# A change to a kernel

A Trainium2 kernel in Tile. Each change is traced through the code before it is run; then its result is given, and at the end why.

## The inputs

From the reference program:

~~~python
D_MODEL = 1024
BATCH = 1
SEQ = 2048
DEPTH = 2
N_A_LAYERS = DEPTH // 2
N_B_LAYERS = DEPTH - N_A_LAYERS
EPS = 1e-6
CHUNK = 128
A_WIDTH = 2 * D_MODEL
A_GROUP_WIDTH = 256
A_GROUPS = A_WIDTH // A_GROUP_WIDTH
HEAD_DIM = 128
DILATED_GROUPS = ((128, 1), (512, 4), (2048, 16))
N_GROUPS = len(DILATED_GROUPS)
Q_HEADS_PER_GROUP = D_MODEL // HEAD_DIM
KV_HEADS_PER_GROUP = 2
Q_PER_KV = Q_HEADS_PER_GROUP // KV_HEADS_PER_GROUP
N_Q_HEADS = N_GROUPS * Q_HEADS_PER_GROUP
N_KV_HEADS = N_GROUPS * KV_HEADS_PER_GROUP
B_WIDTH = Q_HEADS_PER_GROUP * HEAD_DIM
BAND = 128
kernel_name = "yoco_gmlp_dilated_hybrid"
_drawn_inputs = setup_inputs
def setup_inputs(seed: int = 0) -> dict:
    key = jax.random.key(seed)
    ks = jax.random.split(key, 24)
    nrm = lambda k, shape, sc: jax.random.normal(k, shape, jnp.float32) * sc
    D = D_MODEL
    return {
        "x": nrm(ks[0], (BATCH, SEQ, D), 1.0),
        "c": nrm(ks[1], (BATCH, D), 1.0),
        "a_ada_w": nrm(ks[2], (N_A_LAYERS, D, 3 * D), 0.5 * D ** -0.5),
        "a_ada_b": nrm(ks[3], (N_A_LAYERS, 3 * D), 0.01),
        "a_norm_g": 1.0 + nrm(ks[4], (N_A_LAYERS, D), 0.05),
        "a_w_in": nrm(ks[5], (N_A_LAYERS, D, 3 * A_WIDTH), D ** -0.5),
        "a_sgu_g": 1.0 + nrm(ks[6], (N_A_LAYERS, A_WIDTH), 0.05),
        "a_w_spatial": nrm(ks[7], (N_A_LAYERS, A_GROUPS, CHUNK, CHUNK), 0.5 * CHUNK ** -0.5),
        "a_b_spatial": 1.0 + nrm(ks[8], (N_A_LAYERS, A_GROUPS, CHUNK), 0.01),
        "a_w_out": nrm(ks[9], (N_A_LAYERS, A_WIDTH, D), A_WIDTH ** -0.5),
        "kv_ada_w": nrm(ks[10], (D, 2 * D), 0.5 * D ** -0.5),
        "kv_ada_b": nrm(ks[11], (2 * D,), 0.01),
        "kv_norm_g": 1.0 + nrm(ks[12], (D,), 0.05),
        "w_kv": nrm(ks[13], (D, 2 * N_KV_HEADS * HEAD_DIM), D ** -0.5),
        "k_norm_g": 1.0 + nrm(ks[14], (HEAD_DIM,), 0.05),
        "b_ada_w": nrm(ks[15], (N_B_LAYERS, D, 3 * D), 0.5 * D ** -0.5),
        "b_ada_b": nrm(ks[16], (N_B_LAYERS, 3 * D), 0.01),
        "b_norm_g": 1.0 + nrm(ks[17], (N_B_LAYERS, D), 0.05),
        "b_w_in": nrm(ks[18], (N_B_LAYERS, D, N_Q_HEADS * HEAD_DIM + B_WIDTH), D ** -0.5),
        "b_q_norm_g": 1.0 + nrm(ks[19], (N_B_LAYERS, HEAD_DIM), 0.05),
        "b_w_out": nrm(ks[20], (N_B_LAYERS, B_WIDTH, D), B_WIDTH ** -0.5),
    }
def setup_inputs(seed=0):
    import zlib
    import numpy as np
    out = dict(_drawn_inputs(seed))
    spreads = {}
    factors = {'a_ada_b': 8.0,
     'a_norm_g': 5.043,
     'a_sgu_g': 8.0,
     'a_b_spatial': 8.0,
     'kv_ada_b': 8.0,
     'kv_norm_g': 8.0,
     'k_norm_g': 8.0,
     'b_ada_b': 8.0,
     'b_norm_g': 8.0,
     'b_q_norm_g': 8.0}
    for name, (base, spread) in spreads.items():
        noise = np.random.default_rng([zlib.crc32(name.encode()), seed]).standard_normal(out[name].shape)
        drawn = base * np.exp(spread * noise) if base else spread * noise
        out[name] = __import__('jax').numpy.asarray(drawn.astype(out[name].dtype))
    for name, factor in factors.items():
        out[name] = (out[name] * factor).astype(out[name].dtype)
    return out
~~~

## The kernel

This version passes the check below. Parts that the changes do not touch are left out, as marked.

~~~python
from contextlib import ExitStack
import numpy as np
import concourse.bacc as bacc
import concourse.bass as bass
import concourse.tile as tile
from concourse import mybir
from concourse.bass_utils import run_bass_kernel_spmd
from concourse.masks import make_identity
from concourse._compat import with_exitstack
F32 = mybir.dt.float32
F32R = mybir.dt.float32r
AF = mybir.ActivationFunctionType
ALU = mybir.AluOpType
AX = mybir.AxisListType
P = 128
D = 1024
S = 2048
AW = 2048
NQ = 4
TPQ = 4
QT = TPQ * P
NT = S // P
KT = D // P
EPS = 1e-6
NH = 24
DIL = (1, 4, 16)
BIG = 1.0e30
@with_exitstack
def trunk(ctx, tc, out, x, c, a_ada_w, a_ada_b, a_norm_g, a_w_in, a_sgu_g, a_w_spatial,
          a_b_spatial, a_w_out, kv_ada_w, kv_ada_b, kv_norm_g, w_kv, k_norm_g, b_ada_w,
          b_ada_b, b_norm_g, b_w_in, b_q_norm_g, b_w_out, dbg=None):
    nc = tc.nc
    x = x[0]
    out = out[0]
    a_w_in = a_w_in[0]
    a_w_out = a_w_out[0]
    b_w_in = b_w_in[0]
    b_w_out = b_w_out[0]
    cp = ctx.enter_context(tc.tile_pool(name="cp", bufs=1))
    big = ctx.enter_context(tc.tile_pool(name="big", bufs=6))
    wp = ctx.enter_context(tc.tile_pool(name="wp", bufs=9))
# ... lines 42 to 48 stand in the diff
    ps = ctx.enter_context(tc.tile_pool(name="ps", bufs=4, space=bass.MemoryType.PSUM))
    dp = ctx.enter_context(tc.tile_pool(name="dp", bufs=1, space=bass.MemoryType.DRAM))
    x1d = dp.tile([S, D], F32, name="x1d")
    kvd = dp.tile([S, 3, 512], F32, name="kvd")
    qd = [dp.tile([S, D], F32, name=f"qd{g}") for g in range(3)]
    od = [dp.tile([S, D], F32, name=f"od{g}") for g in range(3)]
    std = [dp.tile([S, 16], F32, name=f"std{g}") for g in range(3)]
    zd = dp.tile([S, D], F32, name="zd")
    gd = dp.tile([2, D], F32, name="gd")
    fillers = []
    def fill(n):
        for _ in range(n):
            if not fillers:
                return
            g = fillers.pop(0)
            try:
                next(g)
                fillers.append(g)
            except StopIteration:
                pass
    rate = [0, 0]
    def tick():
        rate[1] += rate[0]
        n = int(rate[1])
        rate[1] -= n
        fill(n)
    def drain():
        while fillers:
            fill(1)
    def evt(name, dt=F32):
        return ep.tile([P, 512], dt, tag="ev", name=name)
    def pst(name, tag="a"):
        return ps.tile([P, 512], F32, tag=tag, name=name)
    ident = cp.tile([P, P], F32, name="ident")
    make_identity(nc, ident)
    ones = cp.tile([P, 1], F32, name="ones")
    nc.vector.memset(ones, 1.0)
    mhalf = cp.tile([P, 16], F32, name="mhalf")
    nc.vector.memset(mhalf, -0.5)
    vec = evt("vec")
# ... lines 89 to 95 stand in the diff
        n = r.shape[0] // P
        nc.sync.dma_start(vec[o:o + n, 0:P], r.rearrange("(k p) -> k p", p=P))
        off.append(o)
        o += n
    pv = pst("pv")
    nc.tensor.transpose(pv[:, 0:P], vec[:, 0:P], ident)
    cols = cp.tile([P, P], F32, name="cols")
# ... lines 103 to 109 stand in the diff
    dist = cp.tile([P, 256], F32, name="dist")
    nc.gpsimd.iota(dist, pattern=[[-1, 256]], base=P, channel_multiplier=1,
                   allow_small_or_imprecise_dtypes=True)
    nc.gpsimd.affine_select(dist, dist, pattern=[[-1, 256]], compare_op=ALU.is_ge,
# ... lines 114 to 128 stand in the diff
            else:
# ... lines 130 to 146 stand in the diff
        yield from ada_acc(res, w, 2 * D, nm)
        acc = res[0]
        row = xp.tile([1, D], F32, tag="xin", name=f"gr_{nm}")
        nc.sync.dma_start(row, b[:, 2 * D:3 * D])
        for h in range(2):
            pg = pst(f"pg_{nm}{h}")
            nc.tensor.matmul(pg[0:1, :], ones, acc[:, h * 512:(h + 1) * 512], start=True, stop=True)
            nc.vector.tensor_tensor(row[:, h * 512:(h + 1) * 512], pg[0:1, :],
                                    row[:, h * 512:(h + 1) * 512], ALU.add)
        nc.sync.dma_start(gd[i:i + 1, :], row)
    def bcast(src, nm):
        t = bp.tile([P, 512], F32, tag="bc", name=nm)
        nc.sync.dma_start(t, src.broadcast_to([P, 512]))
        return t
    def rstd_of(ssq, n, width, nm):
        t = sp.tile([P, 16], F32, tag="rs", name=nm)
        nc.gpsimd.tensor_scalar(t[:, 0:n], ssq, 1.0 / width, EPS, ALU.mult, ALU.add)
# ... lines 164 to 182 stand in the diff
        nc.tensor.matmul(pt, lh, u[:, 0, :], start=first, stop=False)
        nc.tensor.matmul(pt, lh, u[:, 1, :], start=False, stop=False)
        nc.tensor.matmul(pt, ll, u[:, 0, :], start=False, stop=last)
    def dense(hs, w, n0, nm, evac):
        pts = {}
        for kh, (hh, hl) in enumerate(hs):
            us = wunits(w, kh * KT, n0, f"{nm}_{kh}_")
            for pr in range(2):
                for t in (2 * pr, 2 * pr + 1):
                    if kh == 0:
                        pts[t] = pst(f"pd_{nm}_{t}", "d")
                for k in range(KT):
                    for t in (2 * pr, 2 * pr + 1):
                        sl = slice(t * P, (t + 1) * P)
                        mm3(pts[t], hh[:, k, sl], hl[:, k, sl], us[k],
                            kh == 0 and k == 0, kh == len(hs) - 1 and k == KT - 1)
                for t in (2 * pr, 2 * pr + 1):
# ... lines 200 to 205 stand in the diff
        sq = sp.tile([P, 16], F32, tag="sq", name=f"sq_{nm}")
        for h in range(n):
            j = evt(f"sqj_{nm}{h}")
            nc.scalar.activation(j, src[:, h * 512:(h + 1) * 512], AF.Square,
                                 accum_out=sq[:, h:h + 1])
        if n > 1:
# ... lines 212 to 219 stand in the diff
                    nc.tensor.transpose(pt[:, kk, i * P:(i + 1) * P],
# ... lines 221 to 227 stand in the diff
                                            ALU.mult, ALU.add)
                nc.scalar.activation(hh[:, k2:k2 + 2, tok], h, AF.Copy)
                nc.gpsimd.tensor_tensor(hl[:, k2:k2 + 2, tok], h,
                                        hh[:, k2:k2 + 2, tok].bitcast(F32), ALU.subtract)
# ... lines 232 to 323 stand in the diff
            nc.sync.dma_start(xt, x[(Q * TPQ + t) * P:(Q * TPQ + t + 1) * P, :])
            xts.append(xt)
        hk = (bigr(f"hkh{Q}"), bigr(f"hkl{Q}"))
        hb = (bigr(f"hbh{Q}"), bigr(f"hbl{Q}"))
        for n in range(2):
            gb = bcast(gd[0:1, n * 512:(n + 1) * 512], f"ga{Q}{n}")
            def ev(t, pt, n=n, gb=gb):
                s_ = slice(n * 512, (n + 1) * 512)
                tmp = evt(f"xo{Q}_{n}_{t}")
                nc.vector.tensor_tensor(tmp, pt, gb, ALU.mult)
                nc.gpsimd.tensor_tensor(xts[t][:, s_], xts[t][:, s_], tmp, ALU.add)
                if n == 1:
                    tt = Q * TPQ + t
                    nc.sync.dma_start(x1d[tt * P:(tt + 1) * P, :], xts[t])
                    normalise(xts[t], f"b{tt}")
                    if t % 2 == 1:
                        norm_T(xts[t - 1:t + 1], t // 2, [hk + affk, hb + affb], f"b{Q}_{t}_")
            dense(yT, a_w_out, n * 512, f"o{Q}{n}", ev)
        return hk, hb
    def head_norm_store(pt, nh, nm):
        w = nh * P
        sq = evt(f"hs_{nm}")
        nc.scalar.activation(sq[:, 0:w], pt[:, 0:w], AF.Square)
        s4 = sp.tile([P, 16], F32, tag="sq", name=f"s4_{nm}")
        nc.vector.tensor_reduce(s4[:, 0:nh], sq[:, 0:w].rearrange("p (h d) -> p h d", d=P),
                                AX.X, ALU.add)
        r = rstd_of(s4[:, 0:nh], nh, P, f"hr_{nm}")
        nc.vector.tensor_tensor(sq[:, 0:w].rearrange("p (h d) -> p h d", d=P),
# ... lines 352 to 358 stand in the diff
            return kvd[rows(t), g0:g0 + n // 2, :].rearrange(
                "p g (h two d) -> p g h two d", h=2, two=2)[:, :, :, part, :]
        def ev0(t, pt):
            kt = head_norm_store(pt, 4, f"k0{Q}_{t}").rearrange("p (g h d) -> p g h d", g=2, h=2)
            for g in range(2):
                nc.sync.dma_start(kvs(t, g, 2, 0)[:, 0], kt[:, g])
        def ev1(t, pt):
            kt = head_norm_store(pt, 2, f"k1{Q}_{t}")
            nc.scalar.activation(kt[:, 256:512], pt[:, 256:512], AF.Copy)
            kt = kt.rearrange("p (g h d) -> p g h d", g=2, h=2)
            nc.sync.dma_start(kvs(t, 2, 2, 0)[:, 0], kt[:, 0])
            nc.sync.dma_start(kvs(t, 0, 2, 1)[:, 0], kt[:, 1])
        def ev2(t, pt):
            vt = evt(f"v2{Q}_{t}")
            nc.scalar.activation(vt, pt, AF.Copy)
            vt = vt.rearrange("p (g h d) -> p g h d", g=2, h=2)
            for g in range(2):
                nc.sync.dma_start(kvs(t, 1 + g, 2, 1)[:, 0], vt[:, g])
        for n, ev in enumerate((ev0, ev1, ev2)):
            dense([hk], w_kv, n * 512, f"kv{Q}{n}", ev)
        for n in (4, 5, 2, 3, 0, 1):
            if Q == NQ - 1 and n == 2:
                fillers.append(attend([(2, b) for b in range(16)]))
                rate[0] = 5.4
            def ev(t, pt, n=n):
                qt = head_norm_store(pt, 4, f"q{n}{Q}_{t}")
# ... lines 385 to 390 stand in the diff
                nc.sync.dma_start(zd[rows(t), n * 512:(n + 1) * 512], zt)
            dense([hb], b_w_in, 3 * D + n * 512, f"z{Q}{n}b", ev)
    stat = [cp.tile([P, 16, 16], F32, name=f"stat{g}") for g in range(3)]
    ecnt = [0]
    def blk_rows(t, g, b):
        if g == 0:
            return t[b * P:(b + 1) * P]
        if g == 1:
            n, r = divmod(b, 4)
            v = t.rearrange("(n i r) w -> n r i w", n=4, r=4) if len(t.shape) == 2 else \
                t.rearrange("(n i r) g w -> n r i g w", n=4, r=4)
            return v[n, r]
        v = t.rearrange("(i r) w -> r i w", r=16) if len(t.shape) == 2 else \
            t.rearrange("(i r) g w -> r i g w", r=16)
        return v[b]
    def evac_copy(dst, src):
        ecnt[0] += 1
        if ecnt[0] % 2:
            nc.vector.tensor_copy(dst, src)
        else:
            nc.scalar.activation(dst, src, AF.Copy)
    def geom(g, b):
        prev = None if g == 2 or (g == 0 and b == 0) or (g == 1 and b < 4) else b - (1, 4)[g]
        nk = 1 if prev is None else 2
        return prev, nk, 4 // nk
    def att_kv(g, b):
        prev, nk, _ = geom(g, b)
        kv = xp.tile([P, 2, 512], F32, tag="xin", name=f"kv{g}_{b}")
        if prev is not None:
            nc.sync.dma_start(kv[:, 0, :], blk_rows(kvd, g, prev)[:, g, :])
        nc.sync.dma_start(kv[:, nk - 1, :], blk_rows(kvd, g, b)[:, g, :])
# ... lines 422 to 426 left out
    def att_1(u):
        g, b, kh = u["id"]
        _, nk, _ = geom(g, b)
        if kh == 0:
            pk = pst(f"pk{g}_{b}").rearrange("p (h b j) -> p h b j", h=2, b=2)
            for h in range(2):
                for j in range(nk):
                    nc.tensor.transpose(pk[:, h, j, :], u["kv"][:, j, h, 0, :], ident)
            kT = ap_.tile([P, 2, 2, P], F32, tag="kT", name=f"kT{g}_{b}")
            evac_copy(kT[:, :, 0:nk, :], pk[:, :, 0:nk, :])
            u["kT"] = kT
        pq = pst(f"pq{g}_{b}_{kh}")
        for h in range(4):
            nc.tensor.transpose(pq[:, h * P:(h + 1) * P], u["qt"][:, h * P:(h + 1) * P], ident)
        qT = ap_.tile([P, 512], F32, tag="qT", name=f"qT{g}_{b}_{kh}")
        nc.scalar.activation(qT, pq, AF.Copy, scale=gqk[:, 0:1])
        u["qT"] = qT
    def att_2(u):
        g, b, kh = u["id"]
        _, nk, hp = geom(g, b)
        w = nk * P
        u["pr"] = []
        for c in range(nk):
            psc = pst(f"ps{g}_{b}_{kh}{c}").rearrange("p (h j) -> p h j", h=hp)
            pr = ap_.tile([P, hp, w], F32, tag="pr", name=f"pr{g}_{b}_{kh}{c}")
            c0 = kh * 4 + c * hp
            mneg = stat[g][:, b, c0:c0 + hp]
            lsum = stat[g][:, b, 8 + c0:8 + c0 + hp]
            for i in range(hp):
                h = c * hp + i
                nc.tensor.matmul(psc[:, i, :], u["qT"][:, h * P:(h + 1) * P],
                                 u["kT"][:, kh, 0:nk, :].rearrange("p b j -> p (b j)"),
                                 start=True, stop=True)
                slope = 2.0 ** (-8.0 * (g * 8 + kh * 4 + h + 1) / NH)
                nc.vector.scalar_tensor_tensor(pr[:, i, :], dist[:, 256 - w:256], slope * DIL[g],
                                               psc[:, i, :], ALU.mult, ALU.subtract)
            nc.vector.tensor_reduce(mneg, pr, AX.X, ALU.min)
            for i in range(hp):
                nc.scalar.activation(pr[:, i, :], pr[:, i, :], AF.Exp, bias=mneg[:, i:i + 1],
                                     scale=-1.0, accum_out=lsum[:, i:i + 1])
            u["pr"].append(pr)
    def att_3(u):
        g, b, kh = u["id"]
        _, nk, hp = geom(g, b)
        u["pT"] = []
        for c in range(nk):
            pp = pst(f"pp{g}_{b}_{kh}{c}").rearrange("p (h j q) -> p h j q", h=hp, j=nk)
            for i in range(hp):
                for j in range(nk):
                    nc.tensor.transpose(pp[:, i, j, :], u["pr"][c][:, i, j * P:(j + 1) * P], ident)
            pT = ap_.tile([P, hp, nk, P], F32, tag="pT", name=f"pT{g}_{b}_{kh}{c}")
            evac_copy(pT, pp)
            u["pT"].append(pT)
    def att_4(u):
        g, b, kh = u["id"]
        _, nk, hp = geom(g, b)
        po = pst(f"po{g}_{b}_{kh}")
        for h in range(4):
            for j in range(nk):
                nc.tensor.matmul(po[:, h * P:(h + 1) * P], u["pT"][h // hp][:, h % hp, j, :],
                                 u["kv"][:, j, kh, 1, :], start=j == 0, stop=j == nk - 1)
        ot = evt(f"ot{g}_{b}_{kh}")
        evac_copy(ot, po)
        nc.sync.dma_start(blk_rows(od[g], g, b)[:, kh * 512:(kh + 1) * 512], ot)
    def attend(blocks):
        us = [{"id": (g, b, kh)} for g, b in blocks for kh in range(2)]
        def load(i):
            if i < len(us):
                g, b, kh = us[i]["id"]
                if kh == 0:
                    us[i]["kv"] = us[i + 1]["kv"] = att_kv(g, b)
                us[i]["qt"] = att_q(g, b, kh)
        load(0)
        for i in range(len(us) + 3):
            for k, st in ((3, att_4), (2, att_3), (1, att_2), (0, att_1)):
                if 0 <= i - k < len(us):
                    if k == 0:
                        load(i + 1)
                        if i % 2:
                            us[i]["kT"] = us[i - 1]["kT"]
                    st(us[i - k])
                    yield
    def local_blocks(Q):
        return [(g, b) for b in range(4 * Q, 4 * Q + 4) for g in (0, 1)]
    def finish():
        wo = []
        for n in range(2):
            wh = big.tile([P, KT, 512], F32R, tag="big", name=f"woh{n}")
            wl = big.tile([P, KT, 512], F32R, tag="big", name=f"wol{n}")
            for kk in range(0, KT, 2):
                raw = rp.tile([P, 2, 512], F32, tag="raw", name=f"rawo{n}{kk}")
                nc.sync.dma_start(raw, b_w_out[kk * P:(kk + 2) * P, n * 512:(n + 1) * 512]
                                  .rearrange("(k p) n -> p k n", p=P))
                nc.scalar.activation(wh[:, kk:kk + 2, :], raw, AF.Copy)
                nc.gpsimd.tensor_tensor(wl[:, kk:kk + 2, :], raw,
                                        wh[:, kk:kk + 2, :].bitcast(F32), ALU.subtract)
            wo.append((wh, wl))
        gb = [bcast(gd[1:2, n * 512:(n + 1) * 512], f"gb{n}") for n in range(2)]
        sw = wp.tile([P, 4, 16, 16], F32, tag="w", name="sw")
        st = [sw[:, g] for g in range(3)]
        mn, den = sw[:, 3, :, 0:8], sw[:, 3, :, 8:16]
        def weights(t0, t1):
            for g in range(3):
# ... lines 530 to 532 left out
                elif g == 1:
# ... lines 534 to 536 left out
                elif t0 == 0:
                    nc.sync.dma_start(std[g].rearrange("(i r) c -> i r c", r=16), stat[g])
            ts_ = slice(t0, t1)
# ... lines 540 to 544 left out
            for g in range(3):
                e = st[g][:, ts_, 0:8]
                nc.vector.tensor_tensor(e, m_, e, ALU.subtract)
                nc.scalar.activation(e, e, AF.Exp)
                l = st[g][:, ts_, 8:16]
                nc.vector.tensor_tensor(l, l, e, ALU.mult)
                if g == 0:
                    nc.vector.tensor_copy(d_, l)
                else:
                    nc.vector.tensor_tensor(d_, d_, l, ALU.add)
            nc.vector.reciprocal(d_, d_)
            for g in range(3):
                e = st[g][:, ts_, 0:8]
                nc.vector.tensor_tensor(e, e, d_, ALU.mult)
        weights(0, NT - TPQ)
        fillers.append(attend(local_blocks(NQ - 1)))
        rate[0] = 3.6
        for t in range(NT):
            if t == NT - TPQ - 2:
                drain()
                weights(NT - TPQ, NT)
            rw = slice(t * P, (t + 1) * P)
            og = [wp.tile([P, D], F32, tag="w", name=f"og{t}_{g}") for g in range(3)]
# ... lines 568 to 570 left out
            for h in range(8):
                hs = slice(h * P, (h + 1) * P)
                nc.scalar.activation(y[:, hs], y[:, hs], AF.Copy, scale=st[0][:, t, h:h + 1])
            for g in (1, 2):
                for h in range(8):
                    hs = slice(h * P, (h + 1) * P)
                    nc.vector.scalar_tensor_tensor(y[:, hs], og[g][:, hs], st[g][:, t, h:h + 1],
                                                   y[:, hs], ALU.mult, ALU.add)
            zt = wp.tile([P, D], F32, tag="w", name=f"zt{t}")
            nc.sync.dma_start(zt, zd[rw, :])
            nc.gpsimd.tensor_tensor(y, y, zt, ALU.mult)
            yb = big.tile([P, 2, KT, P], F32R, tag="big", name=f"yb{t}")
            for q in range(2):
                py = pst(f"pyb{t}_{q}").rearrange("p (k t) -> p k t", k=4)
                for kk in range(4):
                    nc.tensor.transpose(py[:, kk, :], y[:, (q * 4 + kk) * P:(q * 4 + kk + 1) * P], ident)
                ks = slice(q * 4, q * 4 + 4)
                nc.scalar.activation(yb[:, 0, ks, :], py, AF.Copy)
                nc.vector.tensor_tensor(yb[:, 1, ks, :], py, yb[:, 0, ks, :].bitcast(F32), ALU.subtract)
            for n in range(2):
                ns = slice(n * 512, (n + 1) * 512)
                xr = evt(f"xr1{t}_{n}")
                nc.sync.dma_start(xr, x1d[rw, ns])
                pt = pst(f"pf{t}_{n}", "d")
                wh, wl = wo[n]
                for k in range(KT):
                    nc.tensor.matmul(pt, yb[:, 0, k, :], wh[:, k, :], start=k == 0, stop=False)
                    nc.tensor.matmul(pt, yb[:, 0, k, :], wl[:, k, :], start=False, stop=False)
                    nc.tensor.matmul(pt, yb[:, 1, k, :], wh[:, k, :], start=False, stop=k == KT - 1)
                o_ = evt(f"of{t}_{n}")
                nc.vector.tensor_tensor(o_, pt, gb[n], ALU.mult)
                nc.gpsimd.tensor_tensor(o_, o_, xr, ALU.add)
                nc.sync.dma_start(out[rw, ns], o_)
# ... lines 604 to 631 stand in the diff
        "a_b_spatial", "a_w_out", "kv_ada_w", "kv_ada_b", "kv_norm_g", "w_kv", "k_norm_g",
        "b_ada_w", "b_ada_b", "b_norm_g", "b_w_in", "b_q_norm_g", "b_w_out")
_OUTS = (((1, S, D), np.float32),)
def kernel(**inputs):
    arrays = {f"in_{n}_dram": np.asarray(inputs[n]) for n in _INS}
    nc = bacc.Bacc("TRN2", target_bir_lowering=False, num_devices=1)
    ins = [nc.dram_tensor(f"in_{n}_dram", np.asarray(inputs[n]).shape,
                          mybir.dt.from_np(np.asarray(inputs[n]).dtype),
                          kind="ExternalInput").ap() for n in _INS]
    outs = [nc.dram_tensor(f"out_{i}_dram", shape, mybir.dt.from_np(np.dtype(dt)),
                           kind="ExternalOutput").ap() for i, (shape, dt) in enumerate(_OUTS)]
    with tile.TileContext(nc) as tc:
        trunk(tc, outs[0], *ins)
    r = run_bass_kernel_spmd(nc, [arrays], core_ids=[0])
    return r.results[0]["out_0_dram"]
~~~

## The check

Each version is built for the chip and then run in the instruction-level simulator with its race detector on. The run must end, and the outputs must be finite and agree with the reference within bounds. A version can fail by a data race, a semaphore race, a deadlock, NaN or inf, wrong values, a read of memory that it has not written, or a refusal by the build. The simulator fills memory that was never written with NaN and refuses most reads of bytes that still belong to an earlier tile. Tile gives a tile its slot at its first write; tiles of one tag take their slots in the order in which the code first writes them, while other ready work may be reordered; a deadlock over slots is found when the kernel is built.

## Change 1, to the kernel above

~~~diff
--- before.py
+++ after.py
@@ -42,7 +42,6 @@
     rp = ctx.enter_context(tc.tile_pool(name="rp", bufs=2))
     xp = ctx.enter_context(tc.tile_pool(name="xp", bufs=4))
     ep = ctx.enter_context(tc.tile_pool(name="ep", bufs=4))
-    vp = ctx.enter_context(tc.tile_pool(name="vp", bufs=1))
     bp = ctx.enter_context(tc.tile_pool(name="bp", bufs=2))
     sp = ctx.enter_context(tc.tile_pool(name="sp", bufs=4))
     ap_ = ctx.enter_context(tc.tile_pool(name="ap", bufs=2))
@@ -89,7 +88,7 @@
     nc.vector.memset(vec[:, 0:P], 0.0)
     rows = [c[0], a_norm_g[0], kv_norm_g, b_norm_g[0],
             a_ada_b[0, 0:2 * D], kv_ada_b, b_ada_b[0, 0:2 * D],
-            a_b_spatial[0].rearrange("g t -> (g t)"), k_norm_g, b_q_norm_g[0]]
+            a_sgu_g[0], k_norm_g, b_q_norm_g[0]]
     off = []
     o = 0
     for r in rows:
@@ -103,7 +102,10 @@
     nc.vector.tensor_copy(cols, pv[:, 0:P])
     sc = cp.tile([P, KT], F32, name="sc")
     nc.scalar.activation(sc, cols[:, off[0]:off[0] + KT], AF.Silu)
-    b_s = cols[:, off[7]:off[7] + 8]
+    sgu = cols[:, off[7]:off[7] + 16]
+    b_s = cp.tile([P, 8, P], F32, name="b_s")
+    nc.sync.dma_start(b_s, a_b_spatial.rearrange("o g t -> o (g t)").broadcast_to([P, 8 * P])
+                      .rearrange("p (g t) -> p g t", g=8))
     gqk = cp.tile([P, 1], F32, name="gqk")
     nc.vector.tensor_scalar(gqk, cols[:, off[8]:off[8] + 1], cols[:, off[9]:off[9] + 1],
                             float(P) ** -0.5, ALU.mult, ALU.mult)
@@ -114,15 +116,10 @@
                             fill=BIG, base=P, channel_multiplier=1)
     nc.gpsimd.affine_select(dist, dist, pattern=[[1, 256]], compare_op=ALU.is_ge,
                             fill=BIG, base=0, channel_multiplier=-1)
-    def ada_acc(res, w, c0, nm, fast=False):
+    def ada_acc(res, w, c0, nm):
         acc = xp.tile([P, D], F32, tag="xin", name=f"acc_{nm}")
         for k in range(KT):
-            if fast:
-                if k % 4 == 0:
-                    wt4 = big.tile([P, 4, D], F32, tag="big", name=f"aw_{nm}{k}")
-                wt = wt4[:, k % 4, :]
-            else:
-                wt = xp.tile([P, D], F32, tag="xin", name=f"aw_{nm}{k}")
+            wt = xp.tile([P, D], F32, tag="xin", name=f"aw_{nm}{k}")
             nc.sync.dma_start(wt, w[k * P:(k + 1) * P, c0:c0 + D])
             if k == 0:
                 nc.vector.tensor_scalar(acc, wt, sc[:, 0:1], None, ALU.mult)
@@ -130,17 +127,17 @@
                 nc.vector.scalar_tensor_tensor(acc, wt, sc[:, k:k + 1], acc, ALU.mult, ALU.add)
             yield
         res.append(acc)
-    def ada_col(dst, w, c0, bo, nm, fast=False):
+    def ada_col(dst, w, c0, bo, nm):
         res = []
-        yield from ada_acc(res, w, c0, nm, fast)
+        yield from ada_acc(res, w, c0, nm)
         acc = res[0]
         pc = pst(f"pc_{nm}")
         for k in range(KT):
             nc.tensor.matmul(pc[:, k:k + 1], acc[:, k * P:(k + 1) * P], ones, start=True, stop=True)
         nc.vector.tensor_tensor(dst, pc[:, 0:KT], cols[:, bo:bo + KT], ALU.add)
-    def ada_affine(dst, w, bo, go, nm, fast=False):
-        yield from ada_col(dst[1], w, 0, bo, nm + "sh", fast)
-        yield from ada_col(dst[0], w, D, bo + KT, nm + "sc", fast)
+    def ada_affine(dst, w, bo, go, nm):
+        yield from ada_col(dst[1], w, 0, bo, nm + "sh")
+        yield from ada_col(dst[0], w, D, bo + KT, nm + "sc")
         nc.vector.scalar_tensor_tensor(dst[0], dst[0], 1.0, cols[:, go:go + KT], ALU.add, ALU.mult)
     def ada_gate(w, b, i, nm):
         res = []
@@ -164,19 +161,21 @@
         nc.gpsimd.tensor_tensor(t[:, 0:n], t[:, 0:n], mhalf[:, 0:n], ALU.pow)
         return t
     wcnt = [0]
-    def wunits(w, k0, n0, nm):
+    def split(hi, lo, src):
+        nc.scalar.activation(hi, src, AF.Copy)
+        i = wcnt[0]
+        wcnt[0] += 1
+        e = nc.gpsimd if i % 4 == 3 else nc.vector
+        e.tensor_tensor(lo, src, hi.bitcast(F32), ALU.subtract)
+    def wunits(w, k0, n0, nm, nk=KT):
         us = []
-        for kk in range(0, KT, 2):
+        for kk in range(0, nk, 2):
             raw = rp.tile([P, 2, 512], F32, tag="raw", name=f"raw_{nm}{kk}")
             nc.sync.dma_start(
                 raw, w[(k0 + kk) * P:(k0 + kk + 2) * P, n0:n0 + 512].rearrange("(k p) n -> p k n", p=P))
             for j in range(2):
                 u = wp.tile([P, 2, 512], F32R, tag="w", name=f"w_{nm}{kk + j}")
-                nc.scalar.activation(u[:, 0, :], raw[:, j, :], AF.Copy)
-                i = wcnt[0]
-                wcnt[0] += 1
-                e = nc.gpsimd if i % 4 == 3 else nc.vector
-                e.tensor_tensor(u[:, 1, :], raw[:, j, :], u[:, 0, :].bitcast(F32), ALU.subtract)
+                split(u[:, 0, :], u[:, 1, :], raw[:, j, :])
                 us.append(u)
         return us
     def mm3(pt, lh, ll, u, first, last):
@@ -200,6 +199,25 @@
                     if kh == len(hs) - 1:
                         evac(t, pts[t])
                     tick()
+    def dense_f(hh, hl, w, n0, nm, evac):
+        pts = [pst(f"pd_{nm}_{i}", "d") for i in range(2)]
+        for kk in range(0, KT, 4):
+            raw = rp.tile([P, 4, 256], F32, tag="raw", name=f"raw_{nm}{kk}")
+            nc.sync.dma_start(
+                raw, w[kk * P:(kk + 4) * P, n0:n0 + 256].rearrange("(k p) n -> p k n", p=P))
+            for j in range(0, 4, 2):
+                u = wp.tile([P, 2, 2, 256], F32R, tag="w", name=f"w_{nm}{kk + j}")
+                split(u[:, 0], u[:, 1], raw[:, j:j + 2, :])
+                for k in (kk + j, kk + j + 1):
+                    for i in range(2):
+                        wh = u[:, 0, k % 2, i * P:(i + 1) * P]
+                        wl = u[:, 1, k % 2, i * P:(i + 1) * P]
+                        nc.tensor.matmul(pts[i], wh, hh[:, k, :], start=k == 0, stop=False)
+                        nc.tensor.matmul(pts[i], wh, hl[:, k, :], start=False, stop=False)
+                        nc.tensor.matmul(pts[i], wl, hh[:, k, :], start=False, stop=k == KT - 1)
+        for i in range(2):
+            evac(i, pts[i])
+            tick()
     def bigr(nm):
         return big.tile([P, KT, QT], F32R, tag="big", name=nm)
     def ssq_of(src, n, nm):
@@ -212,8 +230,9 @@
             nc.vector.tensor_reduce(sq[:, 15:16], sq[:, 0:n], AX.X, ALU.add)
             return sq[:, 15:16]
         return sq[:, 0:1]
-    def norm_T(xts, pr, outs, nm):
-        for k2 in range(0, KT, 2):
+    def norm_T(xts, pr, outs, nm, ks=range(0, KT, 2)):
+        tok = slice(pr * 256, pr * 256 + 256)
+        for k2 in ks:
             pt = pst(f"pt_{nm}{k2}").rearrange("p (k t) -> p k t", k=2)
             for kk in range(2):
                 for i in range(2):
@@ -221,7 +240,6 @@
                                         xts[i][:, (k2 + kk) * P:(k2 + kk + 1) * P], ident)
             for oi, (hh, hl, a, b) in enumerate(outs):
                 h = evt(f"h_{nm}{k2}_{oi}").rearrange("p (k t) -> p k t", k=2)
-                tok = slice(pr * 256, pr * 256 + 256)
                 for kk in range(2):
                     k = k2 + kk
                     nc.vector.tensor_scalar(h[:, kk, :], pt[:, kk, :], a[:, k:k + 1], b[:, k:k + 1],
@@ -232,92 +250,121 @@
     def normalise(xt, nm):
         r = rstd_of(ssq_of(xt, 2, nm), 1, D, f"r_{nm}")
         nc.vector.tensor_scalar(xt, xt, r[:, 0:1], None, ALU.mult)
-    wst = cp.tile([P, 8, 2, P], F32R, name="wst")
+    wst = cp.tile([P, 8, P], F32, name="wst")
     def spatial_weights():
         for g in range(8):
             ws = evt(f"ws{g}")
             nc.sync.dma_start(ws[:, 0:P], a_w_spatial[0, g])
             pw = pst(f"pw{g}")
             nc.tensor.transpose(pw[:, 0:P], ws[:, 0:P], ident)
-            nc.vector.tensor_copy(ws[:, P:2 * P], pw[:, 0:P])
-            nc.gpsimd.affine_select(ws[:, P:2 * P], ws[:, P:2 * P], pattern=[[1, P]],
+            nc.vector.tensor_copy(wst[:, g, :], pw[:, 0:P])
+            nc.gpsimd.affine_select(wst[:, g, :], wst[:, g, :], pattern=[[1, P]],
                                     compare_op=ALU.is_ge, fill=0.0, base=0, channel_multiplier=-1)
-            nc.scalar.activation(wst[:, g, 0, :], ws[:, P:2 * P], AF.Copy)
-            nc.vector.tensor_tensor(wst[:, g, 1, :], ws[:, P:2 * P],
-                                    wst[:, g, 0, :].bitcast(F32), ALU.subtract)
+    def load_x(t):
+        xt = xp.tile([P, D], F32, tag="xin", name=f"x_{t}")
+        nc.sync.dma_start(xt, x[t * P:(t + 1) * P, :])
+        return xt
     def load_hA(Q, aff):
         hA = (bigr(f"hAh{Q}"), bigr(f"hAl{Q}"))
         for pr in range(2):
-            xts = []
+            xts = [load_x(Q * TPQ + pr * 2 + i) for i in range(2)]
             for i in range(2):
-                t = Q * TPQ + pr * 2 + i
-                xt = xp.tile([P, D], F32, tag="xin", name=f"x_{t}")
-                nc.sync.dma_start(xt, x[t * P:(t + 1) * P, :])
-                normalise(xt, f"a{t}")
-                xts.append(xt)
+                normalise(xts[i], f"a{Q * TPQ + pr * 2 + i}")
             norm_T(xts, pr, [hA + aff], f"a{Q}_{pr}_")
         return hA
-    def layer_A(Q, hA, affk, affb):
+    def v_evac(Q, m, sqv, j):
+        def ev(t, pt):
+            mb = m[j // 2][:, t, (j % 2) * 512:(j % 2 + 1) * 512]
+            nc.scalar.activation(mb, pt, AF.Gelu_apprx_tanh)
+            jk = evt(f"jk{Q}_{j}_{t}")
+            nc.scalar.activation(jk, mb, AF.Square, accum_out=sqv[t][:, j:j + 1])
+        return ev
+    def v_tiles(Q):
         m = [big.tile([P, TPQ, D], F32, tag="big", name=f"m{Q}_{h}") for h in range(2)]
-        sqv = [sp.tile([P, 16], F32, tag="sq", name=f"sqv{Q}_{t}") for t in range(TPQ)]
-        def mblk(t, j):
-            return m[j // 2][:, t, (j % 2) * 512:(j % 2 + 1) * 512]
-        for j in range(4):
-            def ev(t, pt, j=j):
-                nc.scalar.activation(mblk(t, j), pt, AF.Gelu_apprx_tanh)
-                jk = evt(f"jk{Q}_{j}_{t}")
-                nc.scalar.activation(jk, mblk(t, j), AF.Square, accum_out=sqv[t][:, j:j + 1])
-            dense([hA], a_w_in, AW + j * 512, f"v{Q}{j}", ev)
-        rv = []
+        return m, [sp.tile([P, 16], F32, tag="sqv", name=f"sqv{Q}_{t}") for t in range(TPQ)]
+    def begin(aff):
+        w = a_ada_w[0]
+        xts = [load_x(t) for t in range(TPQ)]
+        hA = (bigr("hAh0"), bigr("hAl0"))
+        pts = [pst(f"pd_v00_{t}", "d") for t in range(TPQ)]
+        for c in range(4):
+            aw = big.tile([P, KT, 2, 256], F32, tag="big", name=f"aw{c}")
+            for h in range(2):
+                nc.sync.dma_start(aw[:, :, h, :], w[:, h * D + c * 256:h * D + (c + 1) * 256]
+                                  .rearrange("(k p) n -> p k n", p=P))
+            acc = evt(f"acc_a{c}").rearrange("p (h n) -> p h n", h=2)
+            for k in range(KT):
+                if k == 0:
+                    nc.vector.tensor_scalar(acc, aw[:, 0], sc[:, 0:1], None, ALU.mult)
+                else:
+                    nc.vector.scalar_tensor_tensor(acc, aw[:, k], sc[:, k:k + 1], acc, ALU.mult, ALU.add)
+            pc = pst(f"pc_a{c}")
+            for h in range(2):
+                for i in range(2):
+                    nc.tensor.matmul(pc[:, 2 * h + i:2 * h + i + 1], acc[:, h, i * P:(i + 1) * P], ones,
+                                     start=True, stop=True)
+            k2 = slice(2 * c, 2 * c + 2)
+            nc.vector.tensor_tensor(aff[1][:, k2], pc[:, 0:2],
+                                    cols[:, off[4] + 2 * c:off[4] + 2 * c + 2], ALU.add)
+            nc.vector.tensor_tensor(aff[0][:, k2], pc[:, 2:4],
+                                    cols[:, off[4] + KT + 2 * c:off[4] + KT + 2 * c + 2], ALU.add)
+            nc.vector.scalar_tensor_tensor(aff[0][:, k2], aff[0][:, k2], 1.0,
+                                           cols[:, off[1] + 2 * c:off[1] + 2 * c + 2], ALU.add, ALU.mult)
+            us = wunits(a_w_in, 2 * c, AW, f"v00_{c}", 2)
+            if c == 0:
+                for t in range(TPQ):
+                    normalise(xts[t], f"a{t}")
+            for pr in range(2):
+                norm_T(xts[2 * pr:2 * pr + 2], pr, [hA + aff], f"a0_{pr}_", (2 * c,))
+            for k in (2 * c, 2 * c + 1):
+                for t in range(TPQ):
+                    sl = slice(t * P, (t + 1) * P)
+                    mm3(pts[t], hA[0][:, k, sl], hA[1][:, k, sl], us[k - 2 * c], k == 0, k == KT - 1)
+        m, sqv = v_tiles(0)
+        ev = v_evac(0, m, sqv, 0)
+        for t in range(TPQ):
+            ev(t, pts[t])
+        return hA, m, sqv
+    def layer_A(Q, hA, m, sqv, j0):
+        for j in range(j0, 4):
+            dense([hA], a_w_in, AW + j * 512, f"v{Q}{j}", v_evac(Q, m, sqv, j))
         for t in range(TPQ):
             nc.vector.tensor_reduce(sqv[t][:, 15:16], sqv[t][:, 0:4], AX.X, ALU.add)
-            rv.append(rstd_of(sqv[t][:, 15:16], 1, AW, f"rv{Q}_{t}"))
-        for j in range(4):
-            gb = bcast(a_sgu_g[:, j * 512:(j + 1) * 512], f"sg{Q}{j}")
-            def ev(t, pt, j=j, gb=gb):
-                u = evt(f"u{Q}_{j}_{t}")
+            rv = rstd_of(sqv[t][:, 15:16], 1, AW, f"rv{Q}_{t}")
+            for h in range(2):
+                nc.vector.tensor_scalar(m[h][:, t, :], m[h][:, t, :], rv[:, 0:1], None, ALU.mult)
+        mt = [big.tile([P, KT, QT], F32, tag="big", name=f"mt{Q}_{h}") for h in range(2)]
+        def mix(e):
+            pm = pst(f"pm{Q}_{e}")
+            for t in range(TPQ):
+                nc.tensor.matmul(pm[:, t * P:(t + 1) * P], m[e // 8][:, t, (e % 8) * P:(e % 8 + 1) * P],
+                                 wst[:, e // 2, :], start=True, stop=True)
+            nc.vector.scalar_tensor_tensor(
+                mt[e // 8][:, e % 8, :].rearrange("p (c t) -> p c t", t=P),
+                pm.rearrange("p (c t) -> p c t", t=P), sgu[:, e:e + 1],
+                b_s[:, e // 2, :].unsqueeze(1).broadcast_to([P, TPQ, P]), ALU.mult, ALU.add)
+        for j in range(8):
+            def ev(i, pt, j=j):
+                e = 2 * j + i
+                mix(e)
+                u = evt(f"u{Q}_{e}")
                 nc.scalar.activation(u, pt, AF.Gelu_apprx_tanh)
-                vb = mblk(t, j)
-                vs = vp.tile([P, 2, 512], F32R, tag="vs", name=f"vs{Q}_{j}_{t}")
-                nc.scalar.activation(vs[:, 0, :], vb, AF.Copy, scale=rv[t][:, 0:1])
-                nc.vector.scalar_tensor_tensor(vs[:, 1, :], vb, rv[t][:, 0:1],
-                                               vs[:, 0, :].bitcast(F32), ALU.mult, ALU.subtract)
-                pm = pst(f"pm{Q}_{j}_{t}")
-                for gg in range(2):
-                    g = 2 * j + gg
-                    s_ = slice(gg * 256, gg * 256 + 256)
-                    nc.tensor.matmul(pm[:, s_], wst[:, g, 0, :], vs[:, 0, s_], start=True, stop=False)
-                    nc.tensor.matmul(pm[:, s_], wst[:, g, 0, :], vs[:, 1, s_], start=False, stop=False)
-                    nc.tensor.matmul(pm[:, s_], wst[:, g, 1, :], vs[:, 0, s_], start=False, stop=True)
-                nc.vector.tensor_tensor(vb, pm, gb, ALU.mult)
-                for gg in range(2):
-                    g = 2 * j + gg
-                    s_ = slice(gg * 256, gg * 256 + 256)
-                    nc.vector.scalar_tensor_tensor(vb[:, s_], vb[:, s_], b_s[:, g:g + 1], u[:, s_],
-                                                   ALU.add, ALU.mult)
-            dense([hA], a_w_in, j * 512, f"u{Q}{j}", ev)
-        yT = [(bigr(f"y0h{Q}"), bigr(f"y0l{Q}")), None]
-        for j in range(4):
-            def ev(t, pt, j=j):
-                z = evt(f"z{Q}_{j}_{t}")
+                nc.vector.tensor_tensor(mt[e // 8][:, e % 8, :], mt[e // 8][:, e % 8, :], u, ALU.mult)
+            dense_f(*hA, a_w_in, j * 256, f"u{Q}{j}", ev)
+        yT = []
+        for j in range(8):
+            if j % 4 == 0:
+                yT.append((bigr(f"yh{Q}{j}"), bigr(f"yl{Q}{j}")))
+            def ev(i, pt, j=j):
+                e = 2 * j + i
+                z = evt(f"z{Q}_{e}")
                 nc.scalar.activation(z, pt, AF.Silu)
-                nc.gpsimd.tensor_tensor(mblk(t, j), mblk(t, j), z, ALU.mult)
-            dense([hA], a_w_in, 2 * AW + j * 512, f"z{Q}{j}", ev)
-        def ytrans(j):
-            for t in range(TPQ):
-                py = pst(f"py{Q}_{j}_{t}").rearrange("p (k t) -> p k t", k=4)
-                for kk in range(4):
-                    nc.tensor.transpose(py[:, kk, :], mblk(t, j)[:, kk * P:(kk + 1) * P], ident)
-                hh, hl = yT[j // 2]
-                ks = slice((j % 2) * 4, (j % 2) * 4 + 4)
-                tk = slice(t * P, (t + 1) * P)
-                nc.scalar.activation(hh[:, ks, tk], py, AF.Copy)
-                nc.vector.tensor_tensor(hl[:, ks, tk], py, hh[:, ks, tk].bitcast(F32), ALU.subtract)
-        ytrans(0)
-        ytrans(1)
-        yT[1] = (bigr(f"y1h{Q}"), bigr(f"y1l{Q}"))
-        ytrans(2)
-        ytrans(3)
+                y = mt[e // 8][:, e % 8, :]
+                nc.vector.tensor_tensor(y, y, z, ALU.mult)
+                yh, yl = yT[e // 8]
+                nc.scalar.activation(yh[:, e % 8, :], y, AF.Copy)
+                nc.gpsimd.tensor_tensor(yl[:, e % 8, :], y, yh[:, e % 8, :].bitcast(F32), ALU.subtract)
+            dense_f(*hA, a_w_in, 2 * AW + j * 256, f"z{Q}{j}", ev)
         xts = []
         for t in range(TPQ):
             xt = xp.tile([P, D], F32, tag="xin", name=f"xr{Q}_{t}")
@@ -352,7 +399,7 @@
                                 pt[:, 0:w].rearrange("p (h d) -> p h d", d=P),
                                 r[:, 0:nh].unsqueeze(2).broadcast_to([P, nh, P]), ALU.mult)
         return sq
-    def proj_B(Q, hk, hb):
+    def proj_B(Q, hk, hb, ahead):
         def rows(t):
             return slice((Q * TPQ + t) * P, (Q * TPQ + t + 1) * P)
         def kvs(t, g0, n, part):
@@ -385,6 +432,8 @@
                 nc.sync.dma_start(qd[n // 2][rows(t), (n % 2) * 512:(n % 2 + 1) * 512], qt)
             dense([hb], b_w_in, n * 512, f"q{Q}{n}", ev)
         for n in range(2):
+            if n == 1:
+                ahead()
             def ev(t, pt, n=n):
                 zt = evt(f"zb{n}{Q}_{t}")
                 nc.scalar.activation(zt, pt, AF.Silu)
@@ -604,28 +653,29 @@
                 tick()
     affa, affk, affb = (tuple(cp.tile([P, KT], F32, name=f"aff{n}{i}") for i in range(2))
                         for n in "akb")
-    fillers.append(ada_affine(affa, a_ada_w[0], off[4], off[1], "a", fast=True))
-    drain()
-    spatial_weights()
     def rest_of_ada():
         yield from ada_gate(a_ada_w[0], a_ada_b, 0, "ga")
         yield from ada_affine(affk, kv_ada_w, off[5], off[2], "k")
         yield from ada_affine(affb, b_ada_w[0], off[6], off[3], "b")
         yield from ada_gate(b_ada_w[0], b_ada_b, 1, "gb")
+    hA, m, sqv = begin(affa)
+    fillers.append(rest_of_ada())
+    rate[0] = 1
+    spatial_weights()
     for Q in range(NQ):
-        hA = load_hA(Q, affa)
-        if Q == 0:
-            fillers.append(rest_of_ada())
-            rate[0] = 1
-        elif Q == NQ - 1:
+        if Q > 0:
             fillers.append(attend(local_blocks(Q - 1)))
             rate[0] = 1.4
-        hk, hb = layer_A(Q, hA, affk, affb)
+        hk, hb = layer_A(Q, hA, m, sqv, 1 if Q == 0 else 0)
         drain()
-        if 0 < Q < NQ - 1:
-            fillers.append(attend(local_blocks(Q - 1)))
-            rate[0] = 1.5
-        proj_B(Q, hk, hb)
+        nxt = {}
+        def ahead(Q=Q):
+            if Q + 1 < NQ:
+                nxt["hA"] = load_hA(Q + 1, affa)
+        proj_B(Q, hk, hb, ahead)
+        if Q + 1 < NQ:
+            hA = nxt["hA"]
+            m, sqv = v_tiles(Q + 1)
     drain()
     finish()
 _INS = ("x", "c", "a_ada_w", "a_ada_b", "a_norm_g", "a_w_in", "a_sgu_g", "a_w_spatial",
~~~

### Trace

1. Hunks in order.
   - `vp` goes.
   - `vec` rows: `a_b_spatial` gives way to `a_sgu_g`; `sgu` and an SBUF `b_s` [128, 8, 128] are new.
   - `fast` leaves the ada generators.
   - `split` is factored out and `wunits` gains `nk`.
   - `dense_f` is new (two "d" banks, 256 columns, two ticks).
   - `norm_T` gains `ks`.
   - `wst` becomes F32 [128, 8, 128].
   - `load_x`, `v_evac`, `v_tiles` and `begin` are new; `layer_A` is rebuilt with `mt` and feature-major `yT`.
   - `proj_B` gains `ahead`.
   - The driver starts `rest_of_ada` after `begin` and calls `layer_A(Q, hA, m, sqv, 1 if Q == 0 else 0)`.

2. Rows of `vec`: 8+8+8+8+16+16+16 = 80, then `a_sgu_g` takes 80 to 95, and the two head norms take 96 and 97. `sgu` is `off[7]:off[7]+16`, `gqk` uses `off[8]` and `off[9]`. All 98 rows fit in 128. `sgu` column e holds features 128e to 128e+127, which matches `sgu[:, e:e + 1]`.

3. Space: `vp` gives back 4096 bytes and `wst` 4096; `b_s` takes 4096. The "sqv" tag adds four small tiles. `raw` [128, 4, 256] is 4 KiB, as before, and `w` [128, 2, 2, 256] is 4 KiB. `aw` is 8·2·256·4 = 16 KiB, the size of a "big" slot. The total does not grow.

4. `begin`: who writes `aff` before it is read? For c = 0, `aff[1][:, 0:2]` and `aff[0][:, 0:2]` are written from `pc` and `cols`, then `norm_T(..., (2 * c,))` reads columns 0 and 1. For c = 3 it is columns 6 and 7. "xin" holds x_0 to x_3 in four slots, and nothing else asks for "xin" there. The four `pd_v00` banks stay open, each with one group, `start` at k = 0 and `stop` at k = 7. "big": the two hA tiles plus at most four `aw`. This closes by count.

5. `dense_f`: `pts[i]` = sum over k of `wh.T @ hh[:, k, :]`, giving [128 features, 512 tokens]. `k % 2` picks the right half because kk + j is even. `mix` gives m.T·wst as [features, tokens of the chunk], and `b_s[:, e // 2, :]` broadcasts over four chunks with the token innermost. Each transposed chunk starts its own column range, complete in one matmul, so the cleared bits that the Trainium skill's PSUM page warns of lose nothing. Values look right.

6. "big" in `layer_A`: hA 2, m 2, mt 2 fill six slots. m dies after the u loop, so the first yh and yl take its two slots. At z j = 4, `mt[0]` is dead, which frees one slot, but two tiles are wanted. Does the second starve? `yl` for e = 8 must wait for hA. The matmuls of j = 5 to 7 need only hA, raw, w and "d" banks; the Silu, the multiply and the `yh` copy of their evacuations need z, `mt` and `yh`, never that `yl`. So hA can be released after j = 7 and the `yl` writes follow late. Delayed, not stuck.

7. Now "xin", whose fillers are paced by ticks. `rest_of_ada` is one generator. Its yields: gate "ga" 1 to 8, "k" affine 9 to 24, "b" affine 25 to 40, gate "gb" 41 to 48; the gate's tail (`row`, `pg`) runs on next number 49.

8. Ticks for Q = 0 with rate 1. `dense` ticks four times per kh pass: two `pr`, two t, `tick()` outside the `if kh` test. With j0 = 1, v gives 3·4 = 12. The u loop gives 8·2 = 16 and z gives 16. The sum is 44 when the `xr0_` tiles are requested. Previously twelve `dense` calls gave 48, so all eight "gb" steps had been issued.

9. Are `affk` and `affb` written by then? "b" finishes inside next 41, before its yield. 44 is past 41, so `norm_T` with `hk + affk, hb + affb` reads written data. The gate row `gd[0:1]` is written inside next 9. No unwritten read here.

10. At next 44 the "gb" accumulator `acc_gb` has consumed `aw_gb0` to `aw_gb3`. It is still live, since `aw_gb4` to `aw_gb7` are to be added, and it holds one of the four "xin" slots. Next in code order come

    `xt = xp.tile([P, D], F32, tag="xin", name=f"xr{Q}_{t}")`

    for t = 0 to 3. xr0, xr1 and xr2 take the other three slots. xr3 must wait for a release. `aw_gb4` is issued at tick 45, inside the first `dense(yT, ...)`, so its first write stands behind xr3's in the same tag.

11. Who can release a slot?
    - `acc_gb`: only after `aw_gb4` to `aw_gb7` and the `pg` matmuls. Those loads stand behind xr3. No.
    - xr0 and xr1: only after `normalise` and `norm_T(xts[0:2], 0, ...)` at n = 1, t = 1.
    - xr2: only after `norm_T(xts[2:4], 1, ...)`, which reads xr3 as well. No.

12. Can `norm_T` of xr0 and xr1 run ahead? Its `pt_` tile is `pst` with the default tag "a". Tick 49 is the first tick of the kh = 1 pass of n = 0 (45 to 48 are kh = 0). There the gate's tail issues `pg = pst(f"pg_{nm}{h}")`, tag "a" too, first written by `nc.tensor.matmul(pg[0:1, :], ones, acc[...])`. That matmul needs the finished `acc_gb`. The `pt_b...` tiles of n = 1 come later in code, so their first write stands behind `pg`'s although free banks exist.

13. The cycle: xr3's load waits for a slot from xr0 or xr1; their last reader, `norm_T`, waits in tag "a" behind `pg`; `pg` waits for `acc_gb`; that waits for `aw_gb4`; that waits in "xin" behind xr3. Reordering of ready work does not help, as every edge is a data dependence, a full tag or first-write order within a tag.

14. Would the earlier count of 48 have closed the same loop? There `acc_gb` was complete before xr0, so the `pg` matmuls needed nothing more from "xin" and released `acc_gb` for xr3. The missing four ticks decide it.

15. Remaining places. `ahead` in `proj_B` writes the next hA while hb is live: hk is finished, so 2 + 2 fit in six. In Q > 0, `attend` asks for kv in "xin" beside the xr tiles, a further pressure point, but it comes later in code. Operands are legal: no GpSimd access to PSUM is added and the DVE takes one PSUM input at a time.

16. Forecast: the cycle of step 13 depends only on tick counts fixed in Python, so it is met on every schedule while the kernel is built. No other fault was found ahead of it. The expected result is a deadlock over slots in "xin" and PSUM tag "a" in the Q = 0 output projection.

Verdict before the run: it deadlocks (chance of passing: 6 in 100).

### Result

The version deadlocked.

~~~text
DeadlockException: Deadlock detected!
Tile xr0_3_2494 (needed by I-2495, InstDMACopy from kernel.py::371) is waiting for a slot of tag 'xin' of pool 'xp' (bufs=4); all of that tag's slots are held by acc_gb_2394, xr0_0_2488, xr0_1_2490, xr0_2_2492.
Tile ga11_8106 (needed by I-8107, InstDMACopy from kernel.py::156) is waiting for a slot of tag 'bc' of pool 'bp' (bufs=2); all of that tag's slots are held by ga01_2795, ga10_7832.
Tile raw_kv01_0_4_3421 (needed by I-3422, InstDMACopy from kernel.py::174) is waiting for a slot of tag 'raw' of pool 'rp' (bufs=2); all of that tag's slots are held by raw_kv01_0_0_3405, raw_kv01_0_2_3413.
Tile w_kv01_0_1_3410 (needed by I-3411, InstActivation from kernel.py::165) is waiting for a slot of tag 'w' of pool 'wp' (bufs=9); all of that tag's slots are held by w_kv00_0_0_3235, w_kv00_0_1_3238, w_kv00_0_2_3243, w_kv00_0_3_3246, w_kv00_0_4_3251, w_kv00_0_5_3254, w_kv00_0_6_3259, w_kv00_0_7_3262, w_kv01_0_0_3407.
If the tiles on a line above must be live at the same time, raise bufs= for their tag or give some of them another tag.
  line 693, in kernel: with tile.TileContext(nc) as tc:
~~~

## Trying a fix

Steps 10 to 13 found this fault. In the message `xr0_3` waits for `xin` (bufs=4), held by `acc_gb`, `xr0_0`, `xr0_1` and `xr0_2`. A repair must issue all of `rest_of_ada` before `xr0_0`, however many ticks have passed; the lines on `bc`, `raw` and `w` follow.

~~~diff
--- before.py
+++ after.py
@@ -366,4 +366,5 @@
                 nc.gpsimd.tensor_tensor(yl[:, e % 8, :], y, yh[:, e % 8, :].bitcast(F32), ALU.subtract)
             dense_f(*hA, a_w_in, 2 * AW + j * 256, f"z{Q}{j}", ev)
+        drain()
         xts = []
         for t in range(TPQ):
~~~

The drain puts `aw_gb4` to `aw_gb7` and the gate's tail ahead of `xr0_0`, so `acc_gb` can be released without any xr tile. No space is added. For Q > 0 the 48 ticks at 1.4 already exceed the 65 calls that `attend` needs, so the drain finds nothing. The remaining risk is a hidden fault: the late `yl` slot, the hA tiles loaded ahead, or values that no run has yet compared. Steps 6 and 15 close the first two, so passing is likely. Chance of passing: 85 in 100.

The patched version passed the check.

The pass confirms that the loop over slots is gone and that the check finds no second fault behind it; the patched version was not run on a chip. "must issue all of `rest_of_ada`" is too strong: before the change, 48 steps sufficed, the gate's tail coming later. The patch cures the fault, and gives up interleaving the last four steps and that tail with the output projection. Raising `rate[0] = 1` so that the 44 ticks make at least 48 calls is another place to repair it.

## Why change 1 failed

The deciding rule is that tiles of one tag are first written in code order, which the check states. Twelve `dense` calls protected these lines before the change: their 48 ticks issued every load that the last accumulator needs before the first xr tile. The accumulator could then give up its slot, although the gate's tail came later. The edge through PSUM tag "a" follows from the same rule; the message does not name it.

On a chip. The build stops while the instructions are being ordered, so no program exists and nothing reaches a chip.

The trace in hindsight. Steps 7 to 13 decided it, and the recounts hold, as does step 14's contrast. Step 12's order of `pg` before `pt_` rests on the check's rule, not on the message. Step 15 errs on one point: for Q > 0, 48 ticks at 1.4 give 67 calls, and `attend` needs 65, so its kv tiles are all requested before the xr tiles. The patched version leaves the "big" pressure of step 6 untouched and passes, so that pressure caused no deadlock.

To carry over. When a change alters how often `tick()` runs before a group of tiles is requested, recount which filler step is reached there and which slots of that tag a half-finished filler still holds.
